# A change to a kernel

A Trainium2 kernel in raw Bass. Each change is traced through the code before it is run; then its result is given, and at the end why.

## The inputs

From the reference program:

~~~python
D_MODEL = 1024
BATCH = 1
SEQ = 128
DEPTH = 2
DEC_BATCH = 1
DEC_SEQ = 256
PAST_LEN = 128
GRID_W = 64
N_MIXERS = 2
EPS = 1e-6
N_MOD = 9
D_FF = 2816
FFN_RES = 0.5
D_RNN = 1280
RG_BLOCKS = 10
RG_BLOCK = D_RNN // RG_BLOCKS
CONV_W = 4
CONV_PAD_L = (CONV_W - 1) // 2
RG_C = 8.0
GLA_HEADS = 4
GLA_QK = D_MODEL // 2
GLA_V = D_MODEL
GLA_DK = GLA_QK // GLA_HEADS
GLA_DV = GLA_V // GLA_HEADS
GLA_RANK = 16
GLA_TAU = 16.0
GLA_CHUNK = 32
GLA_IN = 2 * GLA_QK + 2 * GLA_V + 2 * GLA_RANK
kernel_name = "hybrid_rglru_gla_diffusion_step"
~~~

The reference program's inputs, by name, type and shape:

~~~text
x_prompt: float32 [1, 128, 1024]
x_sample: float32 [1, 256, 1024]
c: float32 [1, 1024]
state_rglru: float32 [1, 1, 2, 1280]
state_gla: float32 [1, 1, 2, 4, 128, 256]
c_ctx: float32 [1024]
ada_w: float32 [2, 1024, 9216]
ada_b: float32 [2, 9216]
norm_g: float32 [2, 3, 1024]
ffn_w_in: float32 [2, 2, 1024, 5632]
ffn_w_out: float32 [2, 2, 2816, 1024]
rg_w_in: float32 [1, 1024, 2560]
rg_conv_w: float32 [1, 4, 1280]
rg_conv_b: float32 [1, 1280]
rg_w_a: float32 [1, 2, 10, 128, 128]
rg_b_a: float32 [1, 2, 1280]
rg_w_i: float32 [1, 2, 10, 128, 128]
rg_b_i: float32 [1, 2, 1280]
rg_lambda: float32 [1, 2, 1280]
rg_w_out: float32 [1, 1280, 1024]
gla_w_in: float32 [1, 1024, 3104]
gla_w_g2: float32 [1, 2, 16, 512]
gla_b_g: float32 [1, 2, 512]
gla_norm: float32 [1, 1024]
gla_w_out: float32 [1, 1024, 1024]
final_norm: float32 [1024]
~~~

## The kernel

This version passes the check below. Parts that the changes do not touch are left out, as marked.

~~~python
from contextlib import ExitStack
import numpy as np
import concourse.bass as bass
from concourse import mybir
F32 = mybir.dt.float32
F32R = mybir.dt.float32r
U8 = mybir.dt.uint8
ACT = mybir.ActivationFunctionType
ALU = mybir.AluOpType
P = 128
D = 1024
DC = D // P
TP, TS = 128, 256
T = TP + TS
# ... lines 15 to 21 left out
DR = 1280
RC = DR // P
CW = 4
HEADS = 4
DV = 256
RANK = 16
TAU = 16.0
QSCALE = float(P) ** -0.5
NT = T // P
LEVELS = [64, 32, 16, 8, 4, 2, 1]
NLEV = len(LEVELS)
RG_SEQ = [("x", 0), ("x", 1), ("x", 2), ("x", 3), ("x", 4), ("x", 5), ("g", 0), ("b", 0), ("g", 2), ("x", 6),
          ("b", 1), ("g", 3), ("x", 7), ("b", 2), ("g", 4), ("b", 3), ("x", 8), ("b", 4), ("g", 5), ("x", 9),
# ... lines 35 to 40 stand in the diff
X_AFTER_CONV = {4: 1, 5: 2, 6: 5, 7: 6, 8: 7, 9: 8}
B_BANK = [2, 3, 2, 3, 2, 3, 0, 2, 3, 1]
B_AFTER_CONV = {0: 3, 1: 4, 6: 9, 9: 10}
B_AFTER_GELU = {2: 1, 3: 2, 4: 3, 5: 4, 7: 5, 8: 6}
def gates_of(m):
    return (m, m + 1) if m in GATE_PAIRS else (m,)
def block_of(m):
    return RG_AT["g", m] if ("g", m) in RG_AT else RG_AT["g", m - 1]
RING = 4
KH = FC // 2
WMAX = KH * P
PHASES = [("ffn_in0", 2 * FC, DC * P), ("ffn_out0", 2 * DC, WMAX), ("rg", len(RG_SEQ), DC * P),
          ("rg_out", DC, RC * P),
          ("ffn_in1", 2 * FC, DC * P), ("ffn_out1", 2 * DC, WMAX),
          ("ffn_in2", 2 * FC, DC * P), ("ffn_out2", 2 * DC, WMAX),
          ("gla_qk", DC, DC * P), ("gla_v", DC, DC * P), ("gla_r", DC, DC * P), ("gla_out", DC, DC * P),
          ("ffn_in3", 2 * FC, DC * P), ("ffn_out3", 2 * DC, WMAX)]
BASE, WIDTH, COUNT = {}, [], {}
for _name, _n, _w in PHASES:
    assert _n % RING == 0
# ... lines 61 to 66 stand in the diff
ADA_TURN = [6, 4, 4]
ADA_LAST = [2, 4, 4]
ADA_IN = [ADA_TURNS * ADA_TURN[f] + ADA_LAST[f] for f in range(3)]
ADA_OUT = 2 * DC
ADA_OUT_AT = [0, 0, 1, 1, 1, 2, 1, 1, 1, 2, 1, 1, 1, 1, 1, 1]
assert sum(ADA_OUT_AT) == ADA_OUT
assert ADA_START + sum(ADA_IN) + 3 * ADA_OUT == 2 * ADA_PER_LAYER
ADA_RING = 2
SMALL = {}
_at = 0
for _name, _w in [("c", 2 * DC), ("ada_b", 2 * ADA_PER_LAYER), ("norm_g", 6 * DC), ("final_g", DC),
                  ("conv_w", RC * CW), ("conv_b", RC), ("gate_b", 4 * RC), ("lam", 2 * RC), ("h0", 2 * RC),
# ... lines 79 to 82 left out
def build(nc, d):
# ... lines 84 to 86 left out
    def sem(name):
        return ctx.enter_context(nc.semaphore(name))
    with ctx:
        x = sb("x", [P, DC, T])
        raw = sb("raw", [P, RING, WMAX])
        w_hi_sb = sb("w_hi_sb", [P, RING, WMAX], F32R)
        w_lo_sb = sb("w_lo_sb", [P, RING, WMAX], F32R)
# ... lines 94 to 103 left out
        rgc = sb("rgc", [P, 12, 2 * RC])
        rg_state = sb("rg_state", [P, 2, RC])
# ... lines 106 to 125 left out
        gate = sb("gate", [P, RC, T], F32, rg_scope)
        y32 = sb("y32", [P, RC, T], F32, rg_scope)
# ... lines 128 to 133 left out
        y_hi = sb("y_hi", [P, RC, T], F32R, rgy_scope)
        y_lo = sb("y_lo", [P, RC, T], F32R, rgy_scope)
# ... lines 136 to 167 left out
        at = 4 * DV
        bl = extra[:, at:at + 4 * HEADS].rearrange("p (h j) -> p h j", h=HEADS)
        ebl = extra[:, at + 4 * HEADS:at + 6 * HEADS].rearrange("p (h j) -> p h j", h=HEADS)
        at += 6 * HEADS
        zT = extra[0:2 * RANK, at:at + T]
# ... lines 173 to 177 left out
        bank = [ctx.enter_context(nc.psum_tensor(f"bank{i}", [P, 512], F32)) for i in range(4)]
# ... lines 179 to 212 left out
        w_loaded = [sem(f"w_loaded{s}") for s in range(RING)]
        w_hi = sem("w_hi")
        w_split = sem("w_split")
        w_used = sem("w_used")
# ... lines 217 to 249 left out
        conv_done = sem("conv_done")
        xchi_ready = sem("xchi_ready")
        xc_ready = sem("xc_ready")
        gate_done = sem("gate_done")
        tanh_a = sem("tanh_a")
        tanh_i = sem("tanh_i")
        gate_read = sem("gate_read")
        rg_root = sem("rg_root")
        rg_p = sem("rg_p")
        rg_q = sem("rg_q")
        rg_u = sem("rg_u")
        rg_first = sem("rg_first")
# ... lines 262 to 271 stand in the diff
        z_copied = sem("z_copied")
        zz_done = sem("zz_done")
        sp_ready = sem("sp_ready")
        neg_b_ready = sem("neg_b_ready")
        zz_drained = sem("zz_drained")
        b_ready = sem("b_ready")
        v_copied = sem("v_copied")
        d_ready = sem("d_ready")
        d_by_dve = sem("d_by_dve")
        e_ready = sem("e_ready")
        qkt_ready = sem("qkt_ready")
        s_done = sem("s_done")
# ... lines 284 to 323 left out
        STAGE_BEFORE = [None, "ffn_out0", "rg_out", "ffn_out1", "ffn_out2", "gla_out", "ffn_out3"]
# ... lines 325 to 364 left out
        def _(sp):
            def load_block(src, i, b):
                s = b % RING
                sp.dma_start(raw[:, s, 0:src.shape[2]],
                             src[bass.ds(RING * i + b, 1)].rearrange("a p k -> p (a k)")).then_inc(w_loaded[s], 16)
            def phase(name, src):
                base = BASE[name]
                start = 0 if base else 2
                with sp.Fori(start, COUNT[name] // RING) as i:
                    for b in range(RING):
                        sp.wait_ge(w_split, RING * i + (base + b - RING + 1))
                        load_block(src, i, b)
# ... lines 377 to 391 left out
            sp.wait_ge(w_split, 1)
            load_block(d["ffn_in"][0], 0, RING)
            sp.dma_start(extra[:, :], d["c_row"].to_broadcast([P, 2 * D])).then_inc(crow_loaded, 16)
            for b in range(RING + 1, 2 * RING):
                sp.wait_ge(w_split, b - RING + 1)
# ... lines 397 to 399 left out
            for n, (kind, m) in enumerate(RG_SEQ):
                s, g = n % RING, len(gates_of(m))
                sp.wait_ge(w_split, BASE["rg"] + n - RING + 1)
                if kind == "g":
                    sp.dma_start(raw[:, s, 0:g * 4 * P].rearrange("p (a k) -> p a k", a=g),
                                 d["rg_gates"][m:m + g].rearrange("a p k -> p a k")).then_inc(w_loaded[s], 16)
                else:
                    sp.dma_start(raw[:, s, 0:DC * P], d["rg_in"][2 * m + (kind == "b")]).then_inc(w_loaded[s], 16)
            phase("rg_out", d["rg_out"])
# ... lines 409 to 424 left out
        def _(pool):
# ... lines 426 to 433 left out
                with pool.Fori(0, n // ADA_RING) as i:
                    for b in range(ADA_RING):
                        pool.wait_ge(ada_used, ADA_RING * i + (first + b - ADA_RING + 1))
                        pool.wait_ge(consts, 1)
                        pool.dma_start(ada_raw[:, b, :],
                                       d["ada_w"][bass.ds(ADA_RING * i + (first + b), 1)].rearrange("a p k -> p (a k)")
                                       ).then_inc(ada_loaded[b], 16)
            def ada_load(n):
                pool.wait_ge(ada_used, n - ADA_RING + 1)
                pool.dma_start(ada_raw[:, n % ADA_RING, :], d["ada_w"][n]).then_inc(ada_loaded[n % ADA_RING], 16)
            def low_y(m):
# ... lines 445 to 450 stand in the diff
                n_ada += ADA_IN[f]
                if f == 0:
                    pool.wait_ge(w_used, BASE["ffn_out0"])
                    pool.dma_start(mask_in, d["masks"]).then_inc(masks_loaded, 16)
                for n in range(n_ada, n_ada + ADA_OUT):
# ... lines 456 to 462 stand in the diff
                for l, s in enumerate(LEVELS):
                    n = hd * NLEV + l
                    if of_dve(n):
                        continue
                    if n >= 4:
                        pn = n - 4
                        pool.wait_ge(s_done, pn // NLEV * (NLEV + 1) + pn % NLEV + 2)
                    f, b, eq, ek, ref_f, ref_b = halves(hd, s, n)
                    nc.gpsimd.tensor_tensor(eq[:, :, 1, :], f[:, :, 1, :], ref_f, ALU.subtract)
                    nc.gpsimd.tensor_tensor(eq[:, :, 0, :], b[:, :, 0, :], ref_b, ALU.subtract)
                    nc.gpsimd.tensor_tensor(ek[:, :, 0, :], ref_f, f[:, :, 0, :], ALU.subtract)
                    nc.gpsimd.tensor_tensor(ek[:, :, 1, :], ref_b, b[:, :, 1, :], ALU.subtract).then_inc(d_ready, 1)
        @block.tensor
        def _(pe):
            def tile(out, slot, ks, hi, lo, start, stop, at=0):
                for j, k in enumerate(ks):
                    w = slice((at + j) * P, (at + j + 1) * P)
                    pe.matmul(out, w_hi_sb[:, slot, w], hi[k], start=start and j == 0, stop=False)
                    pe.matmul(out, w_hi_sb[:, slot, w], lo[k], start=False, stop=False)
                    last = pe.matmul(out, w_lo_sb[:, slot, w], hi[k], start=False,
# ... lines 483 to 486 left out
            y_chunks = ([y_hi[:, k, :] for k in range(RC)], [y_lo[:, k, :] for k in range(RC)])
# ... lines 488 to 530 left out
            def arriving(base, ks, chunks, hi_ready, ready, n0, early=5, bank=bank, together=RING):
                for b in range(together):
                    pe.wait_ge(w_split, base + b + 1)
                for k in range(early):
                    w = slice(k * P, (k + 1) * P)
                    pe.wait_ge(hi_ready, n0 + k + 1)
                    if k == 0 and hi_ready is hhi_ready:
                        pe.wait_ge(h_prompt, n0 // DC + 1)
                    for b in range(together):
                        pe.matmul(bank[b][:, 0:T], w_hi_sb[:, b, w], chunks[0][k], start=k == 0, stop=False)
                        pe.matmul(bank[b][:, 0:T], w_lo_sb[:, b, w], chunks[0][k], start=False, stop=False)
                    pe.wait_ge(ready, n0 + k + 1)
                    for b in range(together):
                        pe.matmul(bank[b][:, 0:T], w_hi_sb[:, b, w], chunks[1][k], start=False, stop=False)
                pe.wait_ge(ready, n0 + len(ks))
                for b in range(together):
                    tile(bank[b][:, 0:T], b, ks[early:], *chunks, False, True, early).then_inc(w_used, 1)
                for b in range(together, RING):
                    pe.wait_ge(w_split, base + b + 1)
                    tile(bank[b][:, 0:T], b, ks, *chunks, True, True).then_inc(w_used, 1)
            def one_tile_blocks(name, chunks, ks, hi_ready, ready, n0, early=5, together=RING):
                base, n = BASE[name], COUNT[name]
                if base:
                    pe.wait_ge(drained, base)
                    arriving(base, ks, chunks, hi_ready, ready, n0, early, bank, together)
                else:
                    first_tiles()
                with pe.Fori(1, n // RING) as i:
                    for b in range(RING):
                        pe.wait_ge(drained, RING * i + (base + b - RING + 1))
                        pe.wait_ge(w_split, RING * i + (base + b + 1))
                        tile(bank[b][:, 0:T], b, ks, *chunks, True, True).then_inc(w_used, 1)
            def mod_row(k):
# ... lines 564 to 568 left out
                for j in range(DC):
                    for g in range(4):
                        cols = slice(32 * g, 32 * g + 32)
# ... lines 572 to 574 left out
            def first_tiles():
                def part(k, tiles):
                    w = slice(k * P, (k + 1) * P)
                    pe.wait_ge(hhi_ready, k + 1)
                    for b in tiles:
                        if k == 0:
                            pe.wait_ge(w_split, b + 1)
                        pe.matmul(bank[b][:, 0:T], w_hi_sb[:, b, w], h_chunks[0][k], start=k == 0, stop=False)
                        pe.matmul(bank[b][:, 0:T], w_lo_sb[:, b, w], h_chunks[0][k], start=False, stop=False)
                    pe.wait_ge(h_ready, k + 1)
                    for b in tiles:
                        last = pe.matmul(bank[b][:, 0:T], w_hi_sb[:, b, w], h_chunks[1][k], start=False, stop=k == DC - 1)
                        if k == DC - 1:
                            last.then_inc(w_used, 1)
# ... lines 589 to 610 left out
                pe.wait_ge(w_split, RING)
                tile(bank[fourth][:, 0:T], fourth, range(3), *h_chunks, True, False)
                part(DC - 1, three)
                tile(bank[fourth][:, 0:T], fourth, range(3, DC), *h_chunks, False, True, 3).then_inc(w_used, 1)
            def ffn_out(f):
                base, n = BASE[f"ffn_out{f}"], COUNT[f"ffn_out{f}"]
                with pe.Fori(0, n // RING) as i:
                    for b in range(RING):
# ... lines 619 to 623 left out
                        pe.wait_ge(w_split, RING * i + (base + b + 1))
                        tile(bank[t][:, 0:T], b, range(KH * half, KH * half + KH), *a_chunks,
                             half == 0, half == 1).then_inc(w_used, 1)
# ... lines 627 to 634 left out
            base = BASE["rg"]
            pe.wait_ge(drained, base)
            arriving(base, range(DC), h_chunks, hhi_ready, h_ready, DC, DC - 1, bank, RING - 1)
            def gate_tiles(mm):
                n = block_of(mm)
                pe.wait_ge(w_split, BASE["rg"] + n + 1)
                pe.wait_ge(xc_ready, mm + 1)
                at = 4 * (mm - RG_SEQ[n][1])
                for t, out in enumerate((6, 7, 4, 5)):
# ... lines 644 to 647 left out
                    last = tile(bank[out][:, 0:T], n % RING, [0], [xc_hi[:, mm % 3, :]], [xc_lo[:, mm % 3, :]],
                                True, True, at + t)
                    if t == 3 and mm == gates_of(RG_SEQ[n][1])[-1]:
                        last.then_inc(w_used, 1)
                    else:
                        last.then_inc(gate_done, 1)
            for n, (kind, m) in enumerate(RG_SEQ):
                if n < RING:
                    continue
                if (kind, m) in HALF_AHEAD_OF:
                    gate_tiles(HALF_AHEAD_OF[kind, m])
                pe.wait_ge(w_split, base + n + 1)
                if kind == "g":
                    for mm in gates_of(m):
                        if mm not in HALF_AHEAD_OF.values():
                            gate_tiles(mm)
                    continue
                if kind == "x":
                    out = X_BANK[m]
                    pe.wait_ge(conv_done, X_AFTER_CONV[m])
                else:
                    out = B_BANK[m]
                    if m in B_AFTER_CONV:
                        pe.wait_ge(conv_done, B_AFTER_CONV[m])
                    else:
# ... lines 673 to 681 stand in the diff
                tile(bank[b - RING][:, 0:T], b % RING, range(RC), *y_chunks, True, True).then_inc(w_used, 1)
            ffn(1, 2)
            ffn(2, 3)
            norm(4)
            base = BASE["gla_qk"]
            pe.wait_ge(drained, base)
            arriving(base, range(DC), h_chunks, hhi_ready, h_ready, DC * 4, DC - 1, bank, RING - 1)
            for k in range(DC):
                w = slice(2 * RANK * k, 2 * RANK * k + P)
                pe.matmul(bank[4][:, 0:T], wz_hi[:, w], h_hi[:, k, :], start=k == 0, stop=False)
                pe.matmul(bank[4][:, 0:T], wz_hi[:, w], h_lo[:, k, :], start=False, stop=False)
                last = pe.matmul(bank[4][:, 0:T], wz_lo[:, w], h_hi[:, k, :], start=False, stop=k == DC - 1)
            last.then_inc(z_done, 1)
            for b in range(RING, DC):
                pe.wait_ge(drained, base + b - RING + 1)
                pe.wait_ge(w_split, base + b + 1)
                tile(bank[b % RING][:, 0:T], b % RING, range(DC), *h_chunks, True, True).then_inc(w_used, 1)
# ... lines 699 to 701 left out
                for u in ZZ_AT[b - RING]:
                    hd, dr = u // 2, u % 2
                    if u >= 4:
                        pe.wait_ge(zz_drained, u - 3)
                    pe.matmul(bank[4 + u % 4][:, 0:T], wg2[:, dr, hd * P:(hd + 1) * P], zT, start=True,
                              stop=True).then_inc(zz_done, 1)
            def value_part(b, t):
                base = BASE["gla_v"]
                if t == 0:
                    pe.wait_ge(w_split, base + b + 1)
# ... lines 712 to 714 left out
                tok = slice(t * P, (t + 1) * P)
                if b == 0 and t == NT - 1:
                    pe.wait_ge(zz_drained, 2 * HEADS)
                for half in range(2):
                    out = bank[V_BANKS[2 * t + half]][:, :]
                    c = slice(512 * half, 512 * half + 512)
                    pe.matmul(out, h_hi[:, b, tok], w_hi_sb[:, s, c], start=b == 0, stop=False)
                    pe.matmul(out, h_hi[:, b, tok], w_lo_sb[:, s, c], start=False, stop=False)
                    last = pe.matmul(out, h_lo[:, b, tok], w_hi_sb[:, s, c], start=False, stop=b == DC - 1)
                if t == NT - 1:
                    last.then_inc(w_used, 1)
            def r_part(b, half):
                if half == 0:
# ... lines 728 to 731 left out
                    pe.wait_ge(w_split, BASE["gla_r"] + b + 1)
                ks = range(DC // 2 * half, DC // 2 * half + DC // 2)
                last = tile(bank[b % 2][:, 0:T], b % RING, ks, *h_chunks, half == 0, half == 1, ks[0])
                if half:
                    last.then_inc(w_used, 1)
            def level(n):
# ... lines 738 to 747 left out
                for t in range(NT):
                    tok = slice(t * P, (t + 1) * P)
# ... lines 750 to 771 left out
            def outputs(hd):
                pe.wait_ge(st_ready, hd + 1)
                pe.wait_ge(q_ready, hd + 1)
                pe.wait_ge(s_drained, (hd + 1) * (NLEV + 1))
                if hd:
                    pe.wait_ge(o_copied, hd)
                for c in range(2):
                    vc = slice(hd * DV + c * P, hd * DV + (c + 1) * P)
                    cs = slice(c * P, (c + 1) * P)
                    for t in range(NT):
                        tok = slice(t * P, (t + 1) * P)
                        out = bank[6 + c][:, tok]
                        last = pe.matmul(out, vt[:, t, vc], score_buf[hd % 3][:, tok], start=True, stop=t == 0)
                        if t:
                            stok = slice((t - 1) * P, t * P)
                            sf = s0[:, hd, 0, cs] if t == 1 else mst[:, 0, cs]
                            sbk = s0[:, hd, 1, cs] if t == 2 else mst[:, 1, cs]
                            pe.matmul(out, sf, qfb[:, 0, stok], start=False, stop=False)
                            last = pe.matmul(out, sbk, qfb[:, 1, stok], start=False, stop=True)
                last.then_inc(o_done, 1)
            def output_sums(hd, r_blocks):
# ... lines 793 to 795 left out
                for t in range(NT):
                    tok = slice(t * P, (t + 1) * P)
# ... lines 798 to 812 left out
            for s in range(2 * DC):
# ... lines 814 to 833 left out
                if s in OUT_AT:
                    outputs(OUT_AT.index(s))
# ... lines 836 to 839 left out
            base = BASE["gla_out"]
# ... lines 841 to 844 left out
            for b in range(RING - 1):
                pe.wait_ge(w_split, base + b + 1)
            for k in range(DC):
                if k == 4:
                    spread(HEADS - 1)
                w = slice(k * P, (k + 1) * P)
                pe.wait_ge(oghi, k + 1)
                for b in range(RING - 1):
                    out = bank[GLA_OUT_BANK[b]][:, 0:T]
                    pe.matmul(out, w_hi_sb[:, b, w], og_chunks[0][k], start=k == 0, stop=False)
                    pe.matmul(out, w_lo_sb[:, b, w], og_chunks[0][k], start=False, stop=False)
                pe.wait_ge(og_ready, k + 1)
                for b in range(RING - 1):
                    last = pe.matmul(bank[GLA_OUT_BANK[b]][:, 0:T], w_hi_sb[:, b, w], og_chunks[1][k], start=False,
                                     stop=k == DC - 1)
                    if k == DC - 1:
                        last.then_inc(w_used, 1)
            pe.wait_ge(r_copied, DC)
            for b in range(RING - 1, DC):
                pe.wait_ge(w_split, base + b + 1)
                if b >= RING:
                    pe.wait_ge(drained, base + b - RING + 1)
                tile(bank[GLA_OUT_BANK[b % RING]][:, 0:T], b % RING, range(DC), *og_chunks, True, True).then_inc(w_used, 1)
            ffn(3, 5)
            norm(6)
        @block.scalar
        def _(act):
            A = nc.scalar.activation
            seq = Seq(act, act_seq)
# ... lines 874 to 879 stand in the diff
                w = WIDTH[n]
                A(w_hi_sb[:, s, 0:w], raw[:, s, 0:w], ACT.Copy).then_inc(w_hi, 1)
            def ahead(n):
                if n + RING < BLOCKS:
                    hi_of(n + RING)
            def norm_stats(q):
                nc.scalar.preload_act_table_set("sqrt_and_others")
                act.wait_ge(x_sample, q)
                A(sq_last[:, TP:T], x[:, DC - 1, TP:T], ACT.Square).then_inc(sq_sample, 1)
                act.wait_ge(x_ready, DC * q)
                A(sq_last[:, 0:TP], x[:, DC - 1, 0:TP], ACT.Square).then_inc(sq_ready, 1)
# ... lines 891 to 946 left out
            def norm_apply(q, tables):
# ... lines 948 to 950 left out
                for m in range(DC):
                    high_h(q, m)
                    if m == LATE:
                        ahead(BASE[STAGE_BEFORE[q]] + COUNT[STAGE_BEFORE[q]] - 1)
# ... lines 955 to 957 left out
            def ffn_in(f):
                base = BASE[f"ffn_in{f}"]
                def turn(i, first=FC - 2):
                    off = 0 if i is None else i
                    for p in range(2):
                        pp = first + p if i is None else p
                        act.wait_ge(w_used, off * RING + (base + 2 * pp + 1))
# ... lines 965 to 973 left out
                        act.wait_ge(drained, off * RING + (base + 2 * pp + 2))
# ... lines 975 to 991 left out
            def only_weights(name, q=None, per=1):
                for b in range(COUNT[name] - 1):
                    ahead(BASE[name] + b)
# ... lines 995 to 1023 left out
            def key_factors(hd):
# ... lines 1025 to 1029 left out
                for j, (t, dr) in enumerate(((0, 0), (0, 1), (1, 0), (2, 1))):
                    last = A(kbar[:, j, :], bcum[:, hd, dr, t * P:(t + 1) * P], ACT.Exp, bias=bl[:, hd, j:j + 1],
# ... lines 1032 to 1041 left out
            def r_gate(b):
                act.wait_ge(w_used, BASE["gla_r"] + b + 1)
# ... lines 1044 to 1061 left out
            base = BASE["rg"]
            act.wait_ge(rgc_ready, 4)
            def centre_tap(m):
                act.wait_ge(w_used, base + RG_AT["x", m] + 1)
# ... lines 1066 to 1069 left out
            def high_xc(m):
                act.wait_ge(conv_done, m + 1)
                if m == 3:
                    act.wait_ge(gate_done, GATES_BEFORE[1])
                elif m > 3:
                    act.wait_ge(w_used, base + block_of(m - 3) + 1)
                A(xc_hi[:, m % 3, :], xc[:, m % 4, :], ACT.Copy).then_inc(xchi_ready, 1)
            def gates(m):
                n = block_of(m)
                a, s = a_slot[m % 4], s_slot[m % 4]
                col = [slice(dr * RC + m, dr * RC + m + 1) for dr in range(2)]
                for dr in range(2):
# ... lines 1082 to 1094 stand in the diff
                        act.wait_ge(rg_kept, m - 3)
                    A(a[:, dr, :], bank[6 + dr][:, 0:T], ACT.Exp, bias=rgc[:, 2, col[dr]],
# ... lines 1097 to 1102 stand in the diff
            def gelu(m):
                act.wait_ge(w_used, base + RG_AT["b", m] + 1)
                A(gate[:, m, :], bank[B_BANK[m]][:, 0:T], ACT.Gelu_apprx_tanh).then_inc(gelu_ready, 1)
            def high_y(m):
                act.wait_ge(rg_yc, m + 1)
                A(y_hi[:, m, :], y32[:, m, :], ACT.Copy).then_inc(rg_yhi, 1)
            centre_tap(0)
            ahead(base + 0)
            centre_tap(1)
            high_xc(0)
            centre_tap(2)
            ahead(base + 1)
# ... lines 1115 to 1153 left out
            high_y(0)
# ... lines 1155 to 1167 left out
            high_y(1)
# ... lines 1169 to 1181 left out
            high_y(2)
            gates(7)
            ahead(base + 23)
            nc.scalar.preload_act_table_set("sqrt_and_others")
            root(6)
            ahead(base + 24)
            ahead(base + 25)
            root(7)
            nc.scalar.preload_act_table_set("exp_and_others")
            gates(8)
            ahead(base + 26)
# ... lines 1193 to 1214 stand in the diff
            only_weights("ffn_out1", 3, 2)
            norm(3, "silu_and_others")
            ffn_in(2)
            only_weights("ffn_out2", 4, 2)
            norm(4, "natural_log_exp_and_others")
            act.dma_start(wg2[:, :, :], d["wg2"]).then_inc(wg2_loaded, 16)
            for b in range(RING):
                ahead(BASE["gla_qk"] + b)
            act.wait_ge(z_done, 1)
            A(zT, bank[4][0:2 * RANK, 0:T], ACT.Copy).then_inc(z_copied, 1)
            for b in range(RING, DC):
                n = BASE["gla_qk"] + b
                act.wait_ge(w_used, n + 1)
# ... lines 1228 to 1251 left out
            for s in range(2 * DC):
# ... lines 1253 to 1264 left out
                if s == 2 * DC - 1:
# ... lines 1266 to 1273 left out
                    ahead(BASE["gla_v"] + s)
                    break
                ahead(BASE["gla_v"] + s)
                if s == DC - 1:
                    act.wait_ge(w_used, BASE["gla_r"])
# ... lines 1279 to 1288 left out
            for m in (6, 7):
                high_og(m)
            only_weights("gla_out", 5, 1)
            norm(5, "silu_and_others")
            ffn_in(3)
            only_weights("ffn_out3", 6, 2)
            norm_stats(6)
        @block.vector
        def _(dve):
            V = nc.vector
            seq = Seq(dve, dve_seq)
            def lo_of(n, i=None):
# ... lines 1301 to 1307 stand in the diff
                if n + RING < BLOCKS:
                    lo_of(n + RING)
            def take_mods(j0, j1, n, src=None):
                dve.wait_ge(ada_used, n)
                bias = ada_b[:, j0:j1].rearrange("p (j a) -> p j a", a=1).to_broadcast([P, j1 - j0, 2])
                out = mod_all[:, j0:j1, :]
                seq.step(V.tensor_tensor(out, out if src is None else src, bias, ALU.add))
            def ada_block(w, out, n, done, before):
                if before is not None:
                    dve.wait_ge(done, before)
                V.tensor_tensor_reduce(wide[:, :], w, crow[:, 0, :], 1.0, 0.0, ALU.mult, ALU.add,
                                       accum_out=out[:, 0:1]).then_inc(ada_half, 1)
# ... lines 1320 to 1322 left out
            def ada_at(first, b, i=None, per=0):
                n = first + b
                s = n % ADA_RING
                off = 0 if i is None else per * i
                dve.wait_ge(ada_loaded[s], (0 if i is None else i * (16 * per // ADA_RING))
                            + 16 * ((n - ADA_START) // ADA_RING + 1))
                ada_block(ada_raw[:, s, :], mod_all[:, n, :] if i is None else mod_turn[:, b, :],
                          off + (n - ADA_START), ada_used, off + n)
# ... lines 1331 to 1354 left out
            def norm_apply(q):
# ... lines 1356 to 1362 left out
                for m in range(DC):
# ... lines 1364 to 1366 left out
                    if m == LATE:
                        ahead(BASE[STAGE_BEFORE[q]] + COUNT[STAGE_BEFORE[q]] - 1)
# ... lines 1369 to 1382 left out
            def low(q, m):
# ... lines 1384 to 1387 left out
                for t0, n, g in GROUPS:
                    shift = mod[:, layer, 3 * j * DC + m, g:g + 1]
                    last = V.scalar_tensor_tensor(col_major(h_lo[:, m, t0:t0 + n], q, n),
                                                  row_major(tmp_a[:, m % 2, t0:t0 + n], q, n), shift,
                                                  col_major(h_hi[:, m, t0:t0 + n].bitcast(F32), q, n),
                                                  ALU.add, ALU.subtract)
# ... lines 1394 to 1403 left out
            def first_low(k):
# ... lines 1405 to 1414 left out
                V.tensor_tensor(h_lo[:, k, :], tmp_a[:, k % 2, :], h_hi[:, k, :].bitcast(F32),
                                ALU.subtract).then_inc(h_ready, 1)
            def first_phase():
# ... lines 1418 to 1420 left out
                V.sem_inc(y_sample, 1)
                V.sem_inc(h_prompt, 1)
# ... lines 1423 to 1449 left out
                V.sem_inc(ada_used, ADA_START)
            def ffn_in(f, ada=None):
                base = BASE[f"ffn_in{f}"]
# ... lines 1453 to 1464 left out
                def pair(i, p):
                    off = 0 if i is None else i
# ... lines 1467 to 1474 left out
                    dve.wait_ge(silu_ready, off * 4 + (FC * f + pp + 1))
                    dve.wait_ge(w_used, off * 2 * RING + (base + 2 * pp + 2))
                    dve.wait_ge(w_split, off * 2 * RING + min(base + 2 * pp + RING + 1, BLOCKS))
# ... lines 1478 to 1485 left out
                    dve.wait_ge(ahi_ready, off * 4 + (FC * f + pp + 1))
                    at = slice(pp, pp + 1) if i is None else bass.ds(i * 4 + p, 1)
                    lo, hi = (b[:, at, :].rearrange("p a t -> p (a t)") for b in (a_lo, a_hi))
                    V.tensor_tensor(lo, tmp_a[:, two, :], hi.bitcast(F32), ALU.subtract).then_inc(a_ready, 1)
# ... lines 1490 to 1492 left out
                if ada is not None:
                    V.sem_inc(turn_taken, 1)
# ... lines 1495 to 1515 left out
            def ffn_out(f, ada=None):
                base = BASE[f"ffn_out{f}"]
                for b in range(2 * DC):
# ... lines 1519 to 1523 left out
                    if b % 2:
                        m = b // 2
                        dve.wait_ge(w_used, base + b + 1)
# ... lines 1527 to 1529 left out
                        V.sem_inc(drained, 2)
# ... lines 1531 to 1534 left out
            def mixer_out(name, layer, q, norm_q, banks):
                base = BASE[name]
                for b in range(DC):
                    dve.wait_ge(w_used, base + b + 1)
                    update_x(b, q, banks[b % len(banks)], lambda m, g: mod[:, layer, 5 * DC + m, g:g + 1])
                    n_x[0] += 1
                    dve.wait_ge(x_ready, n_x[0])
                    V.sem_inc(drained, 1)
                    if b < DC - 1:
                        ahead(base + b)
                    if 0 < b < DC - 1:
                        add_square(norm_q, b)
            def rg_constants():
# ... lines 1548 to 1550 left out
                seq.step(V.tensor_tensor(wz_lo[:, :], wz, wz_hi[:, :].bitcast(F32), ALU.subtract))
                dve.wait_ge(rgc_ready, 3)
                seq.step(V.tensor_scalar(rgc[:, 9, :], rgc[:, 7, :], -1.0, None, ALU.add))
                seq.step(V.tensor_tensor(rgc[:, 9, :], rgc[:, 6, :], rgc[:, 9, :], ALU.subtract))
# ... lines 1555 to 1575 left out
            base = BASE["rg"]
            taken = Seq(dve, conv_step)
            def taps(m):
# ... lines 1579 to 1581 left out
                for k in (0, 2, 3):
                    s = k - 1
                    w = conv_w[:, m, k:k + 1]
                    to, fr = (slice(1, P), slice(0, P - 1)) if s < 0 else (slice(0, P - s), slice(s, P))
                    V.scalar_tensor_tensor(out3[:, :, to], ps3[:, :, fr], w, out3[:, :, to], ALU.mult, ALU.add)
                    to = slice(2 * P, 2 * P + 1) if s < 0 else slice(2 * P - s, 2 * P)
                    fr = slice(2 * P - 1, 2 * P) if s < 0 else slice(2 * P, 2 * P + s)
# ... lines 1589 to 1593 left out
            def low_xc(m):
                dve.wait_ge(xchi_ready, m + 1)
                V.tensor_tensor(xc_lo[:, m % 3, :], xc[:, m % 4, :], xc_hi[:, m % 3, :].bitcast(F32),
                                ALU.subtract).then_inc(xc_ready, 1)
# ... lines 1598 to 1620 left out
                dve.wait_ge(rg_first, m + 1)
                V.memset(a[:, TP:TP + T:T - 1], 0.0).then_inc(rg_cut, 1)
            def scans(m):
                u, a, s = u_slot[m % 3], a_slot[m % 4], s_slot[m % 4]
                dve.wait_ge(rg_cut, m + 1)
                for dr in range(2):
                    t = slice(None, None, -1) if dr else slice(None)
                    V.tensor_tensor_scan(s[:, dr, t], a[:, dr, t], u[:, dr, t], h0[:, 1, m:m + 1] if dr else 0.0,
                                         ALU.mult, ALU.add).then_inc(rg_scanned, 1)
            def both_ways(m):
                s = s_slot[m % 4]
                dve.wait_ge(rg_scanned, 2 * m + 2)
# ... lines 1633 to 1638 stand in the diff
                V.tensor_tensor(y32[:, m, :], a_slot[m % 4][:, 0, :], gate[:, m, :], ALU.mult).then_inc(rg_yc, 1)
            taps(0)
            ahead(base + 0)
            taps(1)
            low_xc(0)
            ahead(base + 1)
            ahead(base + 2)
            low_xc(1)
            taps(2)
            gated(0)
            ahead(base + 3)
            taps(3)
# ... lines 1651 to 1673 left out
            both_ways(0)
# ... lines 1675 to 1679 left out
            outputs(0)
# ... lines 1681 to 1686 left out
            both_ways(1)
            ahead(base + 14)
            outputs(1)
# ... lines 1690 to 1698 left out
            both_ways(2)
            ahead(base + 17)
            outputs(2)
# ... lines 1702 to 1713 left out
            both_ways(3)
# ... lines 1715 to 1719 left out
            outputs(3)
# ... lines 1721 to 1726 left out
            both_ways(4)
            ahead(base + 23)
            outputs(4)
# ... lines 1730 to 1733 left out
            both_ways(5)
# ... lines 1735 to 1741 left out
            outputs(5)
# ... lines 1743 to 1745 left out
            from_state(7)
            cut(7)
            both_ways(6)
            ahead(base + 27)
            scans(7)
            coefficient(8)
            driven(8)
            from_state(8)
            coefficient(9)
            driven(9)
            both_ways(7)
# ... lines 1757 to 1772 stand in the diff
                take_mods(n_ada, n_ada + ADA_IN[f], n_ada + ADA_IN[f])
                n_ada += ADA_IN[f]
                make_gain(f + 2)
                if f == 1:
                    make_halfgate(1)
                ffn_out(f, n_ada)
                norm(f + 2, n_ada, ADA_OUT)
                n_ada += ADA_OUT
            dve.wait_ge(consts, 4)
            V.tensor_scalar(spare[:, 0:DC], gla_b.rearrange("p d h -> p (d h)"), -1.0, None,
                            ALU.mult).then_inc(neg_b_ready, 1)
            def take_qk(b):
                dve.wait_ge(w_used, BASE["gla_qk"] + b + 1)
                V.tensor_scalar(qk[:, b // 2, b % 2, :], bank[b % RING][:, 0:T], 1.0 if b % 2 else QSCALE, None,
                                ALU.mult).then_inc(drained, 1)
            for b in range(RING):
                take_qk(b)
                ahead(BASE["gla_qk"] + b)
            for b in range(RING, DC):
                ahead(BASE["gla_qk"] + b)
                for u0 in ZZ_AT[b - RING][::2]:
                    hd = u0 // 2
                    made = seq.value()
                    for dr in range(2):
                        dve.wait_ge(zz_drained, u0 + dr + 1)
                        dve.wait_ge(sp_ready, u0 + dr + 1)
                        lg = zz_neg[:, u0 + dr, :]
                        seq.mark(V.scalar_tensor_tensor(lg, lg, -1.0, zz_tmp[(u0 + dr) % 4], ALU.mult, ALU.subtract))
                    for dr in range(2):
                        dve.wait_ge(dve_seq, made + dr + 1)
                        back = slice(None, None, -1) if dr else slice(None)
                        V.tensor_tensor_scan(bcum[:, hd, dr, back], reset[:, :], zz_neg[:, u0 + dr, back],
                                             0.0, ALU.mult, ALU.add).then_inc(b_ready, 1)
            dve.wait_ge(b_ready, 2 * HEADS)
            for j, (dr, t) in enumerate(((0, P - 1), (1, 0), (0, 2 * P - 1), (1, 2 * P))):
                last = V.tensor_scalar(bl[:, :, j], bcum[:, :, dr, t], 1.0 / TAU, None, ALU.mult)
# ... lines 1809 to 1824 left out
            def differences(n):
# ... lines 1826 to 1830 left out
                V.tensor_tensor(eq[:, :, 1, :], f[:, :, 1, :], ref_f, ALU.subtract)
                V.tensor_tensor(eq[:, :, 0, :], b[:, :, 0, :], ref_b, ALU.subtract)
                V.tensor_tensor(ek[:, :, 0, :], ref_f, f[:, :, 0, :], ALU.subtract)
                V.tensor_tensor(ek[:, :, 1, :], ref_b, b[:, :, 1, :], ALU.subtract).then_inc(d_by_dve, 1)
# ... lines 1835 to 1847 left out
            def take_values(j):
                dve.wait_ge(w_used, BASE["gla_r"])
# ... lines 1850 to 1870 left out
            def low_og(hd):
                for m in (2 * hd, 2 * hd + 1):
                    dve.wait_ge(oghi, m + 1)
                    V.tensor_tensor(og_lo[:, m, :], sr[:, m, :], og_hi[:, m, :].bitcast(F32),
                                    ALU.subtract).then_inc(og_ready, 1)
# ... lines 1876 to 1878 left out
            for s in range(2 * DC):
# ... lines 1880 to 1908 left out
                ahead(BASE["gla_v"] + s)
# ... lines 1910 to 1922 left out
            ahead(BASE["gla_v"] + 2 * DC - 1)
# ... lines 1924 to 1926 left out
            V.sem_inc(drained, 2 * DC)
            mixer_out("gla_out", 1, 4, 5, GLA_OUT_BANK)
# ... lines 1929 to 1932 left out
def lay_out(i):
# ... lines 1934 to 1957 left out
    w = m_tiles(i["rg_w_in"][0]).reshape(2, RC, P, DC * P)
    o["rg_in"] = c_(np.stack([w[1], w[0]], axis=1).reshape(2 * RC, P, DC * P))
    g = np.stack([i["rg_w_a"][0], i["rg_w_i"][0]])
    o["rg_gates"] = c_(g.transpose(2, 3, 0, 1, 4).reshape(RC, P, 4 * P))
    o["rg_out"] = m_tiles(i["rg_w_out"][0])
# ... lines 1963 to 1970 left out
    for dr in range(2):
        g2[dr * RANK:(dr + 1) * RANK, dr] = i["gla_w_g2"][0, dr]
# ... lines 1973 to 1984 left out
def kernel(**inputs):
# ... lines 1986 to 1989 left out
    d = {k: nc.dram_tensor(f"in_{k}", v.shape, mybir.dt.from_np(v.dtype), kind="ExternalInput").ap()
         for k, v in arrays.items()}
    outs = {"y": (P, DC, T), "rg_state": (P, 2, RC), "gla_state": (HEADS, P, 2, DV)}
    for k, s in outs.items():
        d[k] = nc.dram_tensor(f"out_{k}", s, F32, kind="ExternalOutput").ap()
# ... lines 1995 to 1997 left out
    rg = r["out_rg_state"].transpose(1, 2, 0).reshape(1, 1, 2, DR)
    gla = r["out_gla_state"].transpose(2, 0, 1, 3).reshape(1, 1, 2, HEADS, P, DV)
    c_ = np.ascontiguousarray
    return c_(y[None, :TP]), c_(y[None, TP:]), c_(rg), c_(gla)
~~~

## The check

Each version is built for the chip and then run in the instruction-level simulator with its race detector on. The run must end, and the outputs must be finite and agree with the reference within bounds. A version can fail by a data race, a semaphore race, a deadlock, NaN or inf, wrong values, a read of memory that it has not written, or a refusal by the build. The simulator fills memory that was never written with NaN and refuses most reads of bytes that still belong to an earlier tile.

## Change 1, to the kernel above

~~~diff
--- before.py
+++ after.py
@@ -35,6 +35,8 @@
           ("g", 6), ("b", 5), ("b", 6), ("b", 7), ("g", 7), ("b", 8), ("b", 9), ("g", 8)]
 RG_AT = {item: n for n, item in enumerate(RG_SEQ)}
 HALF_AHEAD_OF = {("x", 5): 0, ("b", 9): 8}
+RG_OUT_BANK = [6, 7, 4, 5]
+Y_PAIRED, POOL_Y = 5, 6
 GATE_PAIRS = (0, 8)
 GATES_BEFORE = [0, 4, 7, 10, 13, 16, 19, 22, 25, 29]
 X_BANK = [0, 1, 2, 3, 0, 1, 0, 1, 0, 1]
@@ -61,6 +63,7 @@
     BASE[_name], COUNT[_name] = len(WIDTH), _n
     WIDTH += [_w] * _n if _name != "rg" else [DC * P if k != "g" else 4 * P * len(gates_of(m)) for k, m in RG_SEQ]
 BLOCKS = len(WIDTH)
+CAST = [BASE["rg"] + n for n in (8, 12, 14, 15, 16, 17, 18, 19)]
 ADA_PER_LAYER = N_MOD * DC
 ADA_START = 2 * DC
 ADA_TURNS = (FC - 2) // 4
@@ -262,10 +265,12 @@
         rg_cut = sem("rg_cut")
         rg_scanned = sem("rg_scanned")
         rg_kept = sem("rg_kept")
+        w_cast = [sem(f"w_cast{s}") for s in range(RING)]
         rg_sum = sem("rg_sum")
         rg_yc = sem("rg_yc")
         rg_yhi = sem("rg_yhi")
         rg_yready = sem("rg_yready")
+        rg_ytail = sem("rg_ytail")
         rgc_ready = sem("rgc_ready")
         gelu_ready = sem("gelu_ready")
         z_done = sem("z_done")
@@ -445,6 +450,18 @@
                 pool.wait_ge(rg_yhi, m + 1)
                 nc.gpsimd.tensor_tensor(y_lo[:, m, :], y32[:, m, :], y_hi[:, m, :].bitcast(F32),
                                         ALU.subtract).then_inc(rg_yready, 1)
+            def cast_block(at):
+                s, n = at % RING, at - BASE["rg"]
+                kind, m = RG_SEQ[n]
+                pool.wait_ge(w_used, at - RING + 1)
+                w = w_hi_sb[:, s, 0:WIDTH[at]]
+                if kind == "g":
+                    g = len(gates_of(m))
+                    w = w.rearrange("p (a k) -> p a k", a=g)
+                    src = d["rg_gates"][m:m + g].rearrange("a p k -> p a k")
+                else:
+                    src = d["rg_in"][2 * m + (kind == "b")]
+                pool.dma_start(w, src).then_inc(w_cast[s], 16)
             n_ada = ADA_START
             for f in (0, 1, 2):
                 ada_run(n_ada, ADA_IN[f])
@@ -456,7 +473,9 @@
                     ada_load(n)
                 n_ada += ADA_OUT
                 if f == 0:
-                    for m in range(RC):
+                    for n in CAST:
+                        cast_block(n)
+                    for m in range(POOL_Y):
                         low_y(m)
             for hd in range(HEADS):
                 pool.wait_ge(b_ready, 2 * hd + 2)
@@ -673,9 +692,32 @@
                         pe.wait_ge(gelu_ready, B_AFTER_GELU[m])
                 tile(bank[out][:, 0:T], n % RING, range(DC), *h_chunks, True, True).then_inc(w_used, 1)
             base = BASE["rg_out"]
+            def y_step(k, tiles):
+                w = slice(k * P, (k + 1) * P)
+                pe.wait_ge(rg_yhi, k + 1)
+                for b in tiles:
+                    out = bank[RG_OUT_BANK[b]][:, 0:T]
+                    pe.matmul(out, w_hi_sb[:, b, w], y_chunks[0][k], start=k == 0, stop=False)
+                    pe.matmul(out, w_lo_sb[:, b, w], y_chunks[0][k], start=False, stop=False)
+                if k < POOL_Y:
+                    pe.wait_ge(rg_yready, k + 1)
+                else:
+                    pe.wait_ge(rg_ytail, k - POOL_Y + 1)
+                for b in tiles:
+                    last = pe.matmul(bank[RG_OUT_BANK[b]][:, 0:T], w_hi_sb[:, b, w], y_chunks[1][k], start=False,
+                                     stop=k == RC - 1)
+                    if k == RC - 1:
+                        last.then_inc(w_used, 1)
+            pe.wait_ge(w_split, base + 2)
             pe.wait_ge(gate_read, 4 * RC)
+            for k in range(Y_PAIRED):
+                y_step(k, (0, 1))
+            pe.wait_ge(w_split, base + RING)
             pe.wait_ge(rg_p, RC)
-            arriving(base, range(RC), y_chunks, rg_yhi, rg_yready, 0, RC - 2, bank[4:8])
+            for k in range(Y_PAIRED):
+                y_step(k, (2, 3))
+            for k in range(Y_PAIRED, RC):
+                y_step(k, range(RING))
             pe.wait_ge(gelu_ready, RC)
             for b in range(RING, DC):
                 pe.wait_ge(w_split, base + b + 1)
@@ -874,6 +916,8 @@
             def hi_of(n, i=None, per=0):
                 s = n % RING
                 off = 0 if i is None else i
+                if n in CAST:
+                    return
                 act.wait_ge(w_loaded[s], off * 16 + 16 * (n // RING + 1))
                 if i is not None or n >= RING:
                     act.wait_ge(w_used, off * RING + (n - RING + 1))
@@ -1082,13 +1126,16 @@
                     act.wait_ge(gate_done, GATES_BEFORE[m] + dr + 1)
                     A(bank[6 + dr][:, 0:T], bank[6 + dr][:, 0:T], ACT.Tanh, bias=rgc[:, 0, col[dr]],
                       scale=0.5).then_inc(tanh_a, 1)
-                for dr in range(2):
+                def input_gate(dr):
                     if dr == 1 and m == gates_of(RG_SEQ[n][1])[-1]:
                         act.wait_ge(w_used, base + n + 1)
                     else:
                         act.wait_ge(gate_done, GATES_BEFORE[m] + 3 + dr)
                     A(bank[4 + dr][:, 0:T], bank[4 + dr][:, 0:T], ACT.Tanh, bias=rgc[:, 1, col[dr]],
                       scale=0.5).then_inc(tanh_i, 1)
+                for dr in range(2):
+                    if m < RC - 1:
+                        input_gate(dr)
                     act.wait_ge(tanh_a, 2 * m + dr + 1)
                     if m >= 4:
                         act.wait_ge(rg_yc, m - 3)
@@ -1097,6 +1144,9 @@
                       scale=rgc[:, 2, col[dr]]).then_inc(gate_read, 1)
                     A(s[:, dr, :], bank[6 + dr][:, 0:T], ACT.Tanh, bias=rgc[:, 4, col[dr]],
                       scale=rgc[:, 4, col[dr]]).then_inc(gate_read, 1)
+                if m == RC - 1:
+                    input_gate(0)
+                    input_gate(1)
             def root(m):
                 act.wait_ge(gate_read, 4 * m + 4)
                 A(s_slot[m % 4], s_slot[m % 4], ACT.Sqrt, scale=0.25).then_inc(rg_root, 1)
@@ -1193,22 +1243,24 @@
             gates(9)
             ahead(base + 27)
             high_y(3)
+            high_y(4)
             nc.scalar.preload_act_table_set("sqrt_and_others")
             root(8)
             root(9)
+            high_y(5)
             nc.scalar.preload_act_table_set("gelu_apprx_tanh_and_others")
             gelu(6)
-            high_y(4)
             gelu(7)
             gelu(8)
             gelu(9)
-            high_y(5)
             high_y(6)
             high_y(7)
             high_y(8)
             high_y(9)
             act.wait_ge(rg_kept, RC)
             act.dma_start(d["rg_state"], rg_state[:, :, :]).then_inc(state_out, 16)
+            act.wait_ge(w_split, BASE["rg_out"] + RING)
+            act.sem_inc(w_hi, len(CAST))
             only_weights("rg_out", 2, 1)
             norm(2, "silu_and_others")
             ffn_in(1)
@@ -1301,7 +1353,12 @@
                 s = n % RING
                 off = 0 if i is None else i
                 w = WIDTH[n]
-                dve.wait_ge(w_hi, off * 2 * RING + (n + 1))
+                if n in CAST:
+                    dve.wait_ge(w_loaded[s], 16 * (n // RING + 1))
+                    dve.wait_ge(w_cast[s], 16 * len([c for c in CAST if c <= n and c % RING == s]))
+                else:
+                    rounded = n + 1 - (len([c for c in CAST if c < n]) if n < BASE["rg_out"] + RING else 0)
+                    dve.wait_ge(w_hi, off * 2 * RING + rounded)
                 V.tensor_tensor(w_lo_sb[:, s, 0:w], raw[:, s, 0:w], w_hi_sb[:, s, 0:w].bitcast(F32),
                                 ALU.subtract).then_inc(w_split, 1)
             def ahead(n):
@@ -1633,6 +1690,10 @@
                 V.tensor_tensor(a_slot[m % 4][:, 0, :], s[:, 0, :], s[:, 1, :], ALU.add).then_inc(rg_sum, 1)
                 ends = s.rearrange("p d t -> p (d t)")[:, TP - 1:T + 1:T + 1 - TP]
                 V.tensor_copy(rg_state[:, :, m], ends).then_inc(rg_kept, 1)
+            def low_y_tail(m):
+                dve.wait_ge(rg_yhi, m + 1)
+                V.tensor_tensor(y_lo[:, m, :], y32[:, m, :], y_hi[:, m, :].bitcast(F32),
+                                ALU.subtract).then_inc(rg_ytail, 1)
             def outputs(m):
                 dve.wait_ge(rg_sum, m + 1)
                 dve.wait_ge(gelu_ready, m + 1)
@@ -1757,16 +1818,20 @@
             cut(8)
             from_state(9)
             outputs(6)
+            outputs(7)
             scans(8)
+            low_y_tail(6)
             cut(9)
+            both_ways(8)
+            outputs(8)
+            low_y_tail(7)
             scans(9)
-            both_ways(8)
-            outputs(7)
+            low_y_tail(8)
             both_ways(9)
-            outputs(8)
             outputs(9)
+            low_y_tail(9)
             V.sem_inc(drained, len(RG_SEQ))
-            mixer_out("rg_out", 0, 1, 2, [4, 5, 6, 7, 0, 1, 2, 3])
+            mixer_out("rg_out", 0, 1, 2, RG_OUT_BANK + [0, 1, 2, 3])
             norm(2)
             for f in (1, 2):
                 ffn_in(f, n_ada)
~~~

### Trace

1. The hunks in order.
- Constants: `RG_OUT_BANK = [6, 7, 4, 5]`, `Y_PAIRED, POOL_Y = 5, 6`.
- `CAST`: eight absolute block numbers in "rg".
- Semaphores: `w_cast[4]` and `rg_ytail`.
- Pool: `cast_block` DMAs DRAM into `w_hi_sb`; the casts precede `low_y`, which covers only m = 0..5.
- PE: rg_out becomes `y_step` on banks 6, 7, 4, 5.
- ACT: `hi_of` skips CAST, input-gate tanh is moved, `high_y(4)` and `high_y(5)` come earlier, and `w_hi` gains 8.
- DVE: `lo_of` has new waits, `low_y_tail` is added, the tail is reordered, and `mixer_out` gets a new bank list.

2. Block numbering. RG_SEQ has 10 x, 10 b and 8 g entries, so 28. Entries 8, 12, 14, 15, 16, 17, 18, 19 are g2, x7, g4, b3, x8, b4, g5, x9. Every phase length divides by 4, so slots are 0, 0, 2, 3, 0, 1, 2, 3. None is the pair block g0 or g8.

3. Is the cast DMA legal? It goes from F32 DRAM to an F32R tile, issued from `pool`. The Trainium skill's DMA page says a float32r destination always casts and that casts are SWDGE only, so GpSimd is the right issuer. Shapes: x and b give [P, 1024] on both sides; g with g = 1 gives [P, 1, 512] on both. Does the low part stay consistent? `lo_of` subtracts the actual `w_hi_sb` bytes from `raw`, so any rounding to F32R is compensated. That page does not give the rounding rule.

4. Overwrite of `w_hi_sb`. For n = 12, `pool.wait_ge(w_used, at - RING + 1)` is base+9, so block 8's matmuls are complete. DVE's earlier read of that slot precedes `w_split`, hence those matmuls. The next ACT write to slot 0 after 16 is block 20, behind w_used base+17. Closed.

5. DVE on a CAST block. It waits `w_loaded[s]` for `raw` and `w_cast[s]` for the high part. Slot 0 values are 16, 32, 48 for 8, 12, 16. Can two DMAs share `w_cast[0]` in flight? Block 12's cast follows w_used base+9, which required block 8's split and so the full 16. The `w_lo_sb` overwrite is also ordered, since the cast was issued after w_used. SP's reload of `raw` follows w_split. Closed.

6. `w_hi` counts. Block base+9: ACT has made base+10-1 increments; `rounded` = base+10-1. Block base+20: base+21-8 on both sides. Block rg_out+3: minus 8. Block rg_out+4 uses n+1, and ACT has added 8 by then. The add follows `w_split >= rg_out+4`, so all earlier low waits have passed and a sequencer increment cannot satisfy one early. Does that wait hang? DVE splits rg_out+3 at `ahead(base + 27)`, before both_ways(6), and ACT rounds it at its own `ahead(base + 27)` after gates(9). No cycle. Looped `n` values in other phases never equal a CAST number; their off term is unaffected.

7. Pool progress. Before the casts it loads ADA_OUT blocks consumed in ffn_out0, before rg. The casts wait at most w_used base+16. PE reaching base+16 needs w_split base+16, which needs casts 8, 12, 14, 15, needing w_used up to base+12. This is monotone. PE's rg blocks do not wait on y low parts, so delayed `low_y(0)` holds nobody before rg_out.

8. PE rg_out. `w_split base+2` covers blocks 0 and 1; `gate_read 4*RC` frees banks 6 and 7, since the Exp and Tanh reads of those banks carry it. k = 0..4 run on banks 6, 7. Then `w_split base+4` and `rg_p RC` guard banks 4, 5, as the former single wait did. k = 5..9 run on all four. Each bank gets start at k = 0 once and stop at k = 9, so no group clears another's bits. k = 5 waits `rg_yready` 6, pool's last; k = 6 waits `rg_ytail` 1; k = 9 waits 4. `w_used` rises in block order 0..3. `mixer_out` drains 6, 7, 4, 5, 0, 1, 2, 3, matching, with blocks 4..7 on bank[0..3].

9. gates(9). The tanh for banks 4, 5 comes after the four reads of 6, 7. Might a `gate_read` wait have implied tanh_i for banks 4, 5? At rg_out those banks are behind `rg_p`, incremented by DVE consumption of the gate. Closed for the printed reader.

10. New dependence: for m = 9 input_gate(0) too now sits after ACT's waits `rg_yc m-3` and `rg_kept m-3`; input_gate(1) already sat after them for every m >= 4. If DVE consumes tanh_i of m before outputs(m-4), there is a cycle. driven(8) and driven(9) are printed after outputs(5), enough for 5 and 6. The consumer that raises `rg_p` may be gated(m), since gated(0) is printed early. For m = 9 the place of gated(9) is left out, so this cannot be settled. outputs(5) precedes three unprinted lines before from_state(7), a place where gated(9) could stand.

11. ACT tail. high_y(4) needs rg_yc 5 and high_y(5) needs 6. gates(9) already waited rg_yc 6, so both pass at once. All rg matmuls were complete by then through `w_used base+28`. ACT.Copy is named by the skill as a filler in every table set. gelu stays in order 6, 7, 8, 9.

12. DVE tail, run by hand. outputs(6) needs gelu_ready 7 and outputs(7) needs 8; ACT gives these without further DVE work. low_y_tail(6) needs rg_yhi 7: ACT high_y(6) on rg_yc 7, done. both_ways(8) needs rg_scanned 18: scans 0..8 give 18. It overwrites a_slot[0][:, 0] after that scan and outputs(4). outputs(8) needs rg_sum 9. low_y_tail(7) needs rg_yhi 8, from rg_yc 8. scans(9) needs rg_cut 10, from cut(9), printed before both_ways(8). low_y_tail(8) needs rg_yhi 9, on outputs(8). both_ways(9), outputs(9), low_y_tail(9) follow likewise. No circle. `y32` written by DVE is reread after rg_yc then rg_yhi, so the same-engine read-after-write has a semaphore chain. Pool writes y_lo 0..5 and DVE 6..9, disjoint.

13. Weighing. The riskiest new access is the Pool DMA into `w_hi_sb`, closed by `pool.wait_ge(w_used, at - RING + 1)` and DVE's `w_cast` wait. The strongest open doubt is the hang of step 10, resting on unprinted lines. The printed lines give no fault, so the forecast is a pass.

Verdict before the run: it passes the check (chance of passing: 75 in 100).

### Result

The version passed the check. It also gave the right result on a Trainium2 chip.

## Why change 1 passed

A near version failed with a semaphore race:

~~~text
SemaphoreRace: Activation (I-5690) increments semaphore 120:w_hi from 68 to 69 and is not ordered after DVE (I-7627)'s wait for it >= 66, which can be met by Activation (I-5679) (incremented it to 66) and also by this update: on hardware the wait may pass after either.
~~~

From that version to this one:

~~~diff
--- before.py
+++ after.py
@@ -918,5 +918,4 @@
                 off = 0 if i is None else i
                 if n in CAST:
-                    act.sem_inc(w_hi, 1)
                     return
                 act.wait_ge(w_loaded[s], off * 16 + 16 * (n // RING + 1))
@@ -1261,4 +1260,6 @@
             act.wait_ge(rg_kept, RC)
             act.dma_start(d["rg_state"], rg_state[:, :, :]).then_inc(state_out, 16)
+            act.wait_ge(w_split, BASE["rg_out"] + RING)
+            act.sem_inc(w_hi, len(CAST))
             only_weights("rg_out", 2, 1)
             norm(2, "silu_and_others")
@@ -1357,5 +1358,6 @@
                     dve.wait_ge(w_cast[s], 16 * len([c for c in CAST if c <= n and c % RING == s]))
                 else:
-                    dve.wait_ge(w_hi, off * 2 * RING + (n + 1))
+                    rounded = n + 1 - (len([c for c in CAST if c < n]) if n < BASE["rg_out"] + RING else 0)
+                    dve.wait_ge(w_hi, off * 2 * RING + rounded)
                 V.tensor_tensor(w_lo_sb[:, s, 0:w], raw[:, s, 0:w], w_hi_sb[:, s, 0:w].bitcast(F32),
                                 ALU.subtract).then_inc(w_split, 1)
~~~

The easiest place to break was the `w_hi` count, since ACT no longer rounds the eight `CAST` blocks. "rg" starts at block 60 and the first `CAST` block is 68. In the near version ACT did `act.sem_inc(w_hi, 1)` for it: the message's step from 68 to 69. DVE's wait for 66 belongs to block 65. Its true signal is the copy that brings `w_hi` to 66, but nothing orders the bare increment after that wait or after the increments that the wait counted. The deciding rule is in the message: a wait that the increment it counts can meet must not also be met by another update, one that is not ordered after that wait or after the increments that the wait counts. The Trainium skill's PSUM page gives the likely mechanism: sequencer semaphore operations wait only for dispatch of earlier engine work, not its completion.

Here skipped blocks add nothing, and `rounded` subtracts the earlier `CAST` blocks up to `BASE["rg_out"] + RING` = 92. Block 80 waits for 73, and block 91 for 84. ACT pays back eight only after `act.wait_ge(w_split, BASE["rg_out"] + RING)`. `w_split` at 92 means every block through 91 is split, so those waits have passed. The count goes from 84 to 92, and block 92 waits for 93. The cast data has its own `w_cast[s]`, counted per slot. The passing run is in the simulator and on the chip; no chip run of the near version is shown.

The trace in hindsight. The forecast was right. Step 6 decided it: it counts base+9 and base+20 correctly and says of the payback that "all earlier low waits have passed and a sequencer increment cannot satisfy one early", exactly what the near version lacked. Steps 4 and 5 close the buffer reuse and the per-slot `w_cast` counts. One detail of step 6 is false: it puts DVE's `ahead(base + 27)` before `both_ways(6)`, but the code prints it just after `both_ways(6)` and before `scans(7)`; the pass shows that this causes no hang. Step 10 left open a cycle between the moved `input_gate` calls and `rg_yc`, resting on left-out lines; the pass settles that no such hang occurs. Step 9 also took `rg_p` to follow the reads of banks 4 and 5 without the printed line. Step 13 named the Pool DMA as riskiest, though the near run shows the `w_hi` payback was the fragile part.

To carry over. When some items of a counted stream move to another producer, recount every consumer's threshold, and check that any bare `sem_inc` that restores the count is ordered, for each wait it could meet early, after that wait or after the increments that the wait counts.
